# HGRN2 in-block score levels: both directions' keys gathered into one stationary tile per level, with the order on Act, PE and DVE rearranged to match

A Trainium2 kernel in raw Bass, reviewed for correctness before it was run.

## The reference

~~~python
import math
import jax, jax.numpy as jnp
from jax import lax
import numpy as np
D_MODEL = 1024
BATCH = 1
SEQ = 512
DEPTH = 2
N_MIXERS = 2
N_HGRN_LAYERS = (DEPTH + 1) // 2
N_HYENA_LAYERS = DEPTH // 2
HG_EXPAND = 128
HG_HEADS = D_MODEL // HG_EXPAND
HG_DK = HG_EXPAND
HG_DV = D_MODEL // HG_HEADS
HG_CHUNK = 64
HY_SHORT_CONV = 3
HY_FILTER_WIDTH = 64
HY_FILTER_INNER = 2
HY_EMB_DIM = 33
HY_BANDS = (HY_EMB_DIM - 1) // 2
HY_MAX_DECAY = math.log(1e-2) / 0.3
HY_MIN_DECAY = math.log(1e-2) / 1.5
D_FF = 4 * D_MODEL
NORM_EPS = 1e-6
kernel_name = "hybrid_hgrn2_hyena_adaln_encoder"
def rms_norm(x, g):
    xf = x.astype(jnp.float32)
    y = xf * lax.rsqrt(jnp.mean(xf * xf, axis=-1, keepdims=True) + NORM_EPS)
    return (y * g.astype(jnp.float32)).astype(x.dtype)
def adaln_params(c, w, b):
    m = jax.nn.silu(c) @ w + b
    shift, scale, gate = jnp.split(m[:, None, :], 3, axis=-1)
    return shift, scale, gate
def gla_chunk_scan(q, k, v, log_f):
    n, L, H, DK = q.shape
    DV = v.shape[-1]
    C = HG_CHUNK
    nc = L // C
    def to_chunks(a):
        return a.reshape(n, nc, C, H, a.shape[-1]).transpose(1, 0, 3, 2, 4)
    qc, kc, vc, gc = to_chunks(q), to_chunks(k), to_chunks(v), to_chunks(log_f)
    bc = jnp.cumsum(gc, axis=-2)
    lower = jnp.tril(jnp.ones((C, C), dtype=bool))[:, :, None]
    def step(S, inp):
        qt, kt, vt, bt = inp
        rel = bt[:, :, :, None, :] - bt[:, :, None, :, :]
        decay = jnp.where(lower, jnp.exp(jnp.where(lower, rel, 0.0)), 0.0)
        attn = jnp.einsum('nhtd,nhsd,nhtsd->nhts', qt, kt, decay)
        o = (jnp.einsum('nhts,nhsv->nhtv', attn, vt)
             + jnp.einsum('nhtd,nhdv->nhtv', qt * jnp.exp(bt), S))
        b_end = bt[:, :, -1:, :]
        S = (jnp.exp(b_end[:, :, 0, :])[..., None] * S
             + jnp.einsum('nhsd,nhsv->nhdv', kt * jnp.exp(b_end - bt), vt))
        return S, o
    S0 = jnp.zeros((n, H, DK, DV), jnp.float32)
    _, o = lax.scan(step, S0, (qc, kc, vc, bc))
    return o.transpose(1, 0, 3, 2, 4).reshape(n, L, H, DV)
def hgrn2_mixer(h, w_in, lower_bound, norm_g, w_out):
    B, L, _ = h.shape
    proj = (h @ w_in).astype(jnp.float32)
    q, i, z_fwd, z_bwd, gate = jnp.split(proj, 5, axis=-1)
    q = jax.nn.silu(q)
    z = jnp.stack([z_fwd, z_bwd], axis=0)
    lb = lower_bound.astype(jnp.float32)[:, None, None, :]
    log_f = jnp.log(lb + (1.0 - lb) * jax.nn.sigmoid(z))
    k = (1.0 - lb) * jax.nn.sigmoid(-z)
    q2 = jnp.concatenate([q, q[:, ::-1]], axis=0)
    v2 = jnp.concatenate([i, i[:, ::-1]], axis=0)
    k2 = jnp.concatenate([k[0], k[1][:, ::-1]], axis=0)
    g2 = jnp.concatenate([log_f[0], log_f[1][:, ::-1]], axis=0)
    heads = lambda a: a.reshape(2 * B, L, HG_HEADS, -1)
    o = gla_chunk_scan(heads(q2), heads(k2), heads(v2), heads(g2))
    o = o[:B] + o[B:, ::-1]
    o = o * lax.rsqrt(jnp.mean(o * o, axis=-1, keepdims=True) + NORM_EPS)
    o = o * norm_g.astype(jnp.float32) * jax.nn.silu(gate.reshape(B, L, HG_HEADS, HG_DV))
    return (o.reshape(B, L, D_MODEL) @ w_out.astype(jnp.float32)).astype(h.dtype)
def short_conv_centred(u, w, b):
    up = jnp.pad(u, ((0, 0), (1, 1), (0, 0)))
    return up[:, :-2] * w[0] + up[:, 1:-1] * w[1] + up[:, 2:] * w[2] + b
def hyena_filter(L, w_in, w_mid, b, freq, w_out):
    f32 = jnp.float32
    t = jnp.linspace(0.0, 1.0, L, dtype=f32)[:, None]
    bands = jnp.linspace(1e-4, HY_BANDS - 1.0, HY_BANDS, dtype=f32)
    ang = (2.0 * math.pi / L) * jnp.arange(L, dtype=f32)[:, None] * bands
    emb = jnp.concatenate([t, jnp.cos(ang), -jnp.sin(ang)], axis=-1)
    freq = freq.astype(f32)
    b = b.astype(f32)
    hdn = jnp.sin(freq * (emb @ w_in.astype(f32) + b[0]))
    for m in range(HY_FILTER_INNER):
        hdn = jnp.sin(freq * (hdn @ w_mid[m].astype(f32) + b[m + 1]))
    hf = (hdn @ w_out.astype(f32)).reshape(L, 2, D_MODEL)
    deltas = jnp.abs(jnp.linspace(HY_MIN_DECAY, HY_MAX_DECAY, D_MODEL, dtype=f32))
    hf = hf * jnp.exp(-t * deltas)[:, None, :]
    h_fwd, h_bwd = hf[:, 0], hf[:, 1]
    return jnp.concatenate([h_fwd, jnp.zeros((1, D_MODEL), f32), h_bwd[:0:-1]], axis=0)
def hyena_mixer(h, w_in, b_in, conv_w, conv_b, f_w_in, f_w_mid, f_b, f_freq, f_w_out, skip, w_out):
    B, L, _ = h.shape
    u = short_conv_centred(h @ w_in + b_in, conv_w, conv_b)
    x0, x1, v = jnp.split(u, 3, axis=-1)
    z = (x1 * v).astype(jnp.float32)
    filt = hyena_filter(L, f_w_in, f_w_mid, f_b, f_freq, f_w_out)
    zf = jnp.fft.rfft(z, n=2 * L, axis=1)
    hf = jnp.fft.rfft(filt, axis=0)
    y = jnp.fft.irfft(zf * hf[None], n=2 * L, axis=1)[:, :L]
    y = y + skip.astype(jnp.float32) * z
    y = (x0.astype(jnp.float32) * y).astype(h.dtype)
    return y @ w_out
def setup_inputs(seed: int = 0) -> dict:
    key = jax.random.key(seed)
    ks = jax.random.split(key, 24)
    D, NA, NB, W = D_MODEL, N_HGRN_LAYERS, N_HYENA_LAYERS, HY_FILTER_WIDTH
    nrm = lambda k, s: jax.random.normal(k, s, jnp.float32)
    return {
        "x": nrm(ks[0], (BATCH, SEQ, D)),
        "c": nrm(ks[1], (BATCH, D)),
        "ada_w": nrm(ks[2], (DEPTH, 2, D, 3 * D)) * (0.5 * D ** -0.5),
        "ada_b": nrm(ks[3], (DEPTH, 2, 3 * D)) * 0.02,
        "norm_g": 1.0 + 0.02 * nrm(ks[4], (DEPTH, 2, D)),
        "hg_w_in": nrm(ks[5], (NA, D, 5 * D)) * D ** -0.5,
        "hg_lower_bounds": nrm(ks[6], (2, NA, D)) * 0.1,
        "hg_norm_g": 1.0 + 0.02 * nrm(ks[7], (NA, HG_DV)),
        "hg_w_out": nrm(ks[8], (NA, D, D)) * D ** -0.5,
        "hy_w_in": nrm(ks[9], (NB, D, 3 * D)) * D ** -0.5,
        "hy_b_in": nrm(ks[10], (NB, 3 * D)) * 0.02,
        "hy_conv_w": nrm(ks[11], (NB, HY_SHORT_CONV, 3 * D)) * HY_SHORT_CONV ** -0.5,
        "hy_conv_b": nrm(ks[12], (NB, 3 * D)) * 0.02,
        "hy_filt_w_in": nrm(ks[13], (NB, HY_EMB_DIM, W)) * HY_EMB_DIM ** -0.5,
        "hy_filt_w_mid": nrm(ks[14], (NB, HY_FILTER_INNER, W, W)) * W ** -0.5,
        "hy_filt_b": nrm(ks[15], (NB, HY_FILTER_INNER + 1, W)) * 0.1,
        "hy_filt_freq": 1.0 + 0.1 * nrm(ks[16], (NB, W)),
        "hy_filt_w_out": nrm(ks[17], (NB, W, 2 * D)) * (0.05 * W ** -0.5),
        "hy_skip": nrm(ks[18], (NB, D)),
        "hy_w_out": nrm(ks[19], (NB, D, D)) * D ** -0.5,
        "mlp_w1": nrm(ks[20], (DEPTH, D, D_FF)) * D ** -0.5,
        "mlp_w2": nrm(ks[21], (DEPTH, D_FF, D)) * D_FF ** -0.5,
        "final_g": 1.0 + 0.02 * nrm(ks[22], (D,)),
    }
def reference(x, c, ada_w, ada_b, norm_g, hg_w_in, hg_lower_bounds, hg_norm_g, hg_w_out,
              hy_w_in, hy_b_in, hy_conv_w, hy_conv_b, hy_filt_w_in, hy_filt_w_mid, hy_filt_b,
              hy_filt_freq, hy_filt_w_out, hy_skip, hy_w_out, mlp_w1, mlp_w2, final_g):
    lbs = jax.nn.softmax(hg_lower_bounds.astype(jnp.float32), axis=1)
    lbs = jnp.cumsum(lbs, axis=1) - lbs[:, :1]
    for i in range(DEPTH):
        j = i // N_MIXERS
        shift, scale, gate = adaln_params(c, ada_w[i, 0], ada_b[i, 0])
        hn = rms_norm(x, norm_g[i, 0]) * (1.0 + scale) + shift
        if i % N_MIXERS == 0:
            mix = hgrn2_mixer(hn, hg_w_in[j], lbs[:, j], hg_norm_g[j], hg_w_out[j])
        else:
            mix = hyena_mixer(hn, hy_w_in[j], hy_b_in[j], hy_conv_w[j], hy_conv_b[j],
                              hy_filt_w_in[j], hy_filt_w_mid[j], hy_filt_b[j], hy_filt_freq[j],
                              hy_filt_w_out[j], hy_skip[j], hy_w_out[j])
        x = x + gate * mix
        shift, scale, gate = adaln_params(c, ada_w[i, 1], ada_b[i, 1])
        hn = rms_norm(x, norm_g[i, 1]) * (1.0 + scale) + shift
        x = x + gate * (jnp.square(jax.nn.relu(hn @ mlp_w1[i])) @ mlp_w2[i])
    return rms_norm(x, final_g)
_drawn_inputs = setup_inputs
def setup_inputs(seed=0):
    import zlib
    import numpy as np
    out = dict(_drawn_inputs(seed))
    spreads = {}
    factors = {'norm_g': 3.208,
     'hg_norm_g': 8.0,
     'hy_b_in': 5.838,
     'hy_conv_b': 5.377,
     'hy_filt_freq': 5.112,
     'final_g': 2.834}
    for name, (base, spread) in spreads.items():
        noise = np.random.default_rng([zlib.crc32(name.encode()), seed]).standard_normal(out[name].shape)
        drawn = base * np.exp(spread * noise) if base else spread * noise
        out[name] = __import__('jax').numpy.asarray(drawn.astype(out[name].dtype))
    for name, factor in factors.items():
        out[name] = (out[name] * factor).astype(out[name].dtype)
    return out
~~~

## The kernel before

This version passed the check below.

Parts that the change does not touch are left out, as marked.

~~~python
import math
from contextlib import ExitStack
import numpy as np
import concourse.bass as bass
from concourse import mybir
F32 = mybir.dt.float32
F32R = mybir.dt.float32r
U8 = mybir.dt.uint8
ALU = mybir.AluOpType
ACT = mybir.ActivationFunctionType
P = 128
D = 1024
L = 512
KT = D // P
TT = L // P
HEADS = 8
D_FF = 4 * D
CHUNKS = D_FF // D
EPS = 1e-6
FW = 64
EMB = 33
BANDS = (EMB - 1) // 2
LEVELS = [1 << n for n in range(7)]
GROUPS = 4
GC = D // GROUPS
FT = L // 4 // P * 2
S_HG_IN = 0
S_HG_OUT = S_HG_IN + 5 * HEADS
S_MLP0 = S_HG_OUT + KT
S_HY_IN = S_MLP0 + 16 * CHUNKS
S_HY_OUT = S_HY_IN + 6 * GROUPS
S_MLP1 = S_HY_OUT + KT
N_SLABS = S_MLP1 + 16 * CHUNKS
STAGE_SLOTS = 6
HY_ORDER = ((1, 0), (2, 0), (1, 1), (2, 1), (0, 0), (0, 1))
TOKEN_TILES = [0, 256, 1, 257]
A_C, A_ADA_B = 0, 8
B_NORM_G, B_FINAL_G, B_LOWER, B_HEAD_G = 0, 32, 40, 56
TWO_PI_HIGH = 6.28125
TWO_PI_LOW = 2.0 * math.pi - TWO_PI_HIGH
ROUNDER = 12582912.0
class At:
# ... lines 43 to 56 left out
    def v(self):
        return self.c if self.i is None or self.k == 0 else self.i * self.k + self.c
def view(tile, offset, *dims):
    whole = tile[:]
    return bass.AP(tensor=whole.tensor, offset=offset, ap=[list(whole.ap[0])] + [list(d) for d in dims])
# ... lines 62 to 87 left out
def hybrid_encoder(nc, x, c, ada_w, ada_b, norm_g, hg_w_in, hg_lower_bounds, hg_norm_g, hg_w_out,
# ... lines 89 to 91 left out
    spectrum = nc.dram_tensor("filter_spectrum", (GROUPS, P, 2, 4, GC), F32, kind="Internal").ap()
    with ExitStack() as ctx:
        def sb(name, shape, dt=F32, stack=ctx):
            return stack.enter_context(nc.sbuf_tensor(name, shape, dt))
        def sem(name):
            return ctx.enter_context(nc.semaphore(name))
        bank = [ctx.enter_context(nc.psum_tensor(f"bank{b}", [P, 512], F32)) for b in range(8)]
# ... lines 99 to 126 left out
        with ExitStack() as st:
            x_nat = stage[:, 0:4].rearrange("p t k n -> p t (k n)")
            rows_a = sb("rows_a", [104, P], stack=st)
            rows_b = sb("rows_b", [57, P], stack=st)
# ... lines 131 to 138 left out
            taps_tmp = sb("taps_tmp", [FW, L], stack=st)
            hidden, angle, turns = sum_sq[0:FW], tmp_b[0:FW], (std[0:FW], taps_tmp[:])
            rates = sq[:].rearrange("p a n -> p (a n)")
            minus_t = sb("minus_t", [P, 4], stack=st)
            skip_row = sb("skip_row", [1, D], stack=st)
            taps0 = tmp_b[0:1].rearrange("p a n -> p (a n)")
            decay = stage[:, 4:6].rearrange("p t k n -> p t (k n)")
            taps = sb("taps", [P, 2, 4, D], stack=st)
            tab_s = sb("tab_s", [P, 4, 2, 256], stack=st)
            even_s = tmp_a
            h_out = sb("h_out", [P, 4, L], stack=st)
            ada_w0 = sb("ada_w0", [P, 4, D], stack=st)
            ada_acc0 = sb("ada_acc0", [P, 2, D], stack=st)
        h_hi = sb("h_hi", [P, KT, L], F32R)
        h_lo = sb("h_lo", [P, KT, L], F32R)
        with ExitStack() as st:
            KK = [sb(f"KK{b}", [P, 2, L], stack=st) for b in range(2)]
            QQ = [sb(f"QQ{b}", [P, 2, L], stack=st) for b in range(2)]
            gates = sb("gates", [P, 3, L], stack=st)
            own = sb("own", [P, L], stack=st)
            values = [sb(f"values{b}", [P, TT, P], stack=st) for b in range(2)]
            out_gate = sb("out_gate", [P, L], stack=st)
            block_gates = {h: sb(f"block_gates{h}", [P, 3, L // h], stack=st) for h in LEVELS[1:] + [128]}
            scores = sb("scores", [P, TT, L], stack=st)
            q_sig, g_sig = sq[:, 0], sq[:, 1]
            q_silu = sb("q_silu", [P, L], stack=st)
            i_T = sb("i_T", [P, L], stack=st)
            f_pos = sb("f_pos", [P, L], stack=st)
            f_neg = sb("f_neg", [P, L], stack=st)
            mask = sb("mask", [P, len(LEVELS), P], U8, stack=st)
            ada_w1 = sb("ada_w1", [P, 2, D], stack=st)
            ada_acc1 = sb("ada_acc1", [P, 1, D], stack=st)
        with ExitStack() as st:
            ada_w2 = sb("ada_w2", [P, 8, D], stack=st)
            ada_acc2 = sb("ada_acc2", [P, 2, D], stack=st)
        with ExitStack() as st:
            tab_f = sb("tab_f", [P, 4, 2, 256], stack=st)
# ... lines 176 to 182 left out
            H = [sb(f"H{b}", [P, 4, GC], stack=st) for b in range(2)]
            ZH = sb("ZH", [P, 4, GC], stack=st)
            even_z = std[:].rearrange("p (a n) -> p a n", a=2)
            Z = tmp_a[:].rearrange("p b (a n) -> p (b a) n", a=2)
            Y = sq[:].rearrange("p b (a n) -> p (b a) n", a=2)
            folded = sb("folded", [P, 2, 2, 2, GC], stack=st)
        with ExitStack() as st:
            o_nat = sb("o_nat", [P, TT, D], stack=st)
        weight_landed = [sem(f"weight_landed{j}") for j in range(STAGE_SLOTS)]
        weight_cast, weight_split = sem("weight_cast"), sem("weight_split")
        half_done, slab_done = sem("half_done"), sem("slab_done")
        evicted = [sem("evicted_even"), sem("evicted_odd")]
        sq_ready, sum_ready, mean_ready, std_ready, rstd_ready, rstd_spread = map(sem, (
            "sq_ready", "sum_ready", "mean_ready", "std_ready", "rstd_ready", "rstd_spread"))
        scaled_ready, a_hi_ready, a_lo_ready, final_ready = map(sem, (
            "scaled_ready", "a_hi_ready", "a_lo_ready", "final_ready"))
        relu_sq_ready, h_hi_ready, h_lo_ready = map(sem, ("relu_sq_ready", "h_hi_ready", "h_lo_ready"))
        ada_landed = [sem(f"ada_landed{n}") for n in range(8)]
        ada_summed, ada_columns, mod_ready, gain_ready = map(sem, (
            "ada_summed", "ada_columns", "mod_ready", "gain_ready"))
        consts_set, rows_landed, ident_landed, x_landed, filt_landed = map(sem, (
            "consts_set", "rows_landed", "ident_landed", "x_landed", "filt_landed"))
        rows_turned, params_ready, c_sig_ready, c_silu_ready = map(sem, (
            "rows_turned", "params_ready", "c_sig_ready", "c_silu_ready"))
        lb_step, lb_exp = sem("lb_step"), sem("lb_exp")
        x_turned, x_ready = sem("x_turned"), sem("x_ready")
        w_even_ready, pre_sine, angle_step, hidden_ready = map(sem, (
            "w_even_ready", "pre_sine", "angle_step", "hidden_ready"))
        taps_raw, decay_ready, taps_ready, tap0_step = map(sem, (
            "taps_raw", "decay_ready", "taps_ready", "tap0_step"))
        spec_parts, spec_even, spec_ready, spec_stored = map(sem, (
            "spec_parts", "spec_even", "spec_ready", "spec_stored"))
        q_sig_ready, q_ready, i_turned, values_ready = map(sem, (
            "q_sig_ready", "q_ready", "i_turned", "values_ready"))
        f_pos_ready, gate_ready, key_ready, query_ready, own_ready = map(sem, (
            "f_pos_ready", "gate_ready", "key_ready", "query_ready", "own_ready"))
        g_sig_ready, own_sum_ready = sem("g_sig_ready"), sem("own_sum_ready")
        level_scores, diag_scores, level_keys, level_queries, level_gates = map(sem, (
            "level_scores", "diag_scores", "level_keys", "level_queries", "level_gates"))
        far_scores, far_copied, mixed, mixed_sq, head_mean, head_std, head_rstd, head_spread = map(sem, (
            "far_scores", "far_copied", "mixed", "mixed_sq", "head_mean", "head_std", "head_rstd", "head_spread"))
        normed_ready, gated_ready, o_hi_ready, o_lo_ready = map(sem, (
            "normed_ready", "gated_ready", "o_hi_ready", "o_lo_ready"))
        mask_landed, mask_set = sem("mask_landed"), sem("mask_set")
        tables_landed, H_landed0, H_landed1, pad_set, group_ready = map(sem, (
            "tables_landed", "H_landed0", "H_landed1", "pad_set", "group_ready"))
        conv_step, z_ready, z_turned, z_t_ready = map(sem, ("conv_step", "z_ready", "z_turned", "z_t_ready"))
        z_parts, z_even, Z_ready, ZH_ready, Y_ready, folded_ready = map(sem, (
            "z_parts", "z_even", "Z_ready", "ZH_ready", "Y_ready", "folded_ready"))
        y_ready, y_gated, y_hi_ready, y_lo_ready = map(sem, ("y_ready", "y_gated", "y_hi_ready", "y_lo_ready"))
        o_turned, o_copied, stored = map(sem, ("o_turned", "o_copied", "stored"))
        hg_in, hy_in = hg_w_in[0], hy_w_in[0]
        def columns(w, first):
            return w[:, first:first + P].rearrange("(k p) n -> p k n", p=P)
        block = ctx.enter_context(nc.Block())
        @block.sync
        def _(sp):
# ... lines 240 to 260 left out
            ):
                sp.dma_start(dst, src).then_inc(filt_landed, 16)
            def load_ada(q, buffer, first):
                m, third, k = q // 24, q // 8 % 3, q % 8
                slots = buffer[:].shape[1]
                if q >= first + slots:
                    sp.wait_ge(ada_summed, q - slots + 1)
                src = ada_w[m // 2, m % 2, k * P:(k + 1) * P, third * D:(third + 1) * D]
                sp.dma_start(buffer[:, (q - first) % slots], src).then_inc(ada_landed[q % 8], 16)
            def load_slab(s, slot, src, wait=None):
                if wait is not None:
                    sp.wait_ge(weight_split, 2 * wait)
                sp.dma_start(stage[:, slot], src).then_inc(weight_landed[slot], 16)
            for q in range(4):
                load_ada(q, ada_w0, 0)
# ... lines 276 to 303 left out
            def mlp(i, s0, with_ada):
                for ch in range(CHUNKS):
                    for n in range(16):
# ... lines 307 to 313 left out
                        load_slab(s, n % 4, src, s - 3)
            sp.wait_ge(o_lo_ready, HEADS)
            sp.wait_ge(ada_columns, 6)
            mlp(0, S_MLP0, True)
# ... lines 318 to 375 left out
        def _(pe):
# ... lines 377 to 423 left out
            def norm_mean(m):
                pe.wait_ge(sum_ready, 8 * (m + 1))
                if m == 1:
                    pe.wait_ge(gated_ready, HEADS)
                if m:
                    pe.wait_ge(scaled_ready, 8 * m)
# ... lines 430 to 439 left out
            pe.wait_ge(params_ready, 4)
            pe.matmul(bank[4][0:FW], f_w_in[:], embT[:], start=True, stop=True).then_inc(pre_sine, 1)
            def turn_x(k):
                if k == 0:
# ... lines 444 to 450 left out
            for m in range(2):
                pe.wait_ge(hidden_ready, m + 1)
                pe.matmul(bank[4][0:FW], f_w_mid[:, m], hidden, start=True, stop=True).then_inc(pre_sine, 1)
                for k in range(4 * m, 4 * m + 4):
                    turn_x(k)
# ... lines 456 to 458 left out
            for j, start in enumerate(TOKEN_TILES):
                for part in range(2):
                    for half in range(2):
                        if n >= 2:
                            pe.wait_ge(taps_ready, n - 1)
                        pe.matmul(bank[4 + n % 2][:], hidden[:, start:start + 255:2],
                                  (w_even[:] if part == 0 else f_w_out[:, 1])[:, half * 512:half * 512 + 512],
                                  start=True, stop=True).then_inc(taps_raw, 1)
                        n += 1
            pe.wait_ge(x_ready, 8)
# ... lines 469 to 488 left out
            pe.wait_ge(spec_ready, 16)
            def turn_values(h):
                pe.wait_ge(evicted[(5 * h + 1) % 2], (5 * h + 1) // 2 + 1)
                if h >= 2:
                    pe.wait_ge(far_copied, 3 * h - 5)
                for t in range(TT):
                    ins = pe.transpose(bank[4][:, t * P:(t + 1) * P], i_T[:, t * P:(t + 1) * P], ident[:])
                ins.then_inc(i_turned, 1)
            def own_scores(h):
                pe.wait_ge(own_ready, h + 1)
                if h:
                    pe.wait_ge(far_copied, 3 * h)
                for t in range(TT):
                    ins = pe.matmul(bank[2][:, t * P:(t + 1) * P], own[:, t * P:(t + 1) * P], ones[:],
                                    start=True, stop=True)
                ins.then_inc(level_scores, 1)
            def level(h, n):
                width = LEVELS[n]
                if n == 0:
                    pe.wait_ge(query_ready, 2 * h + 2)
                    pe.wait_ge(key_ready, 2 * h + 2)
                else:
                    pe.wait_ge(level_keys, 8 * h + n)
                    pe.wait_ge(level_queries, 8 * h + n)
                    pe.wait_ge(diag_scores, 8 * h + n)
                halves = ([2 * width, 64 // width], [1, width])
                for t in range(TT):
                    for back in range(2):
                        at = t * P + (0 if back else width)
                        ins = pe.matmul(view(bank[3 - n % 2], at, *halves), KK[h % 2][:, back, t * P:(t + 1) * P],
                                        view(QQ[h % 2], (1 - back) * L + at, *halves), start=True, stop=True)
                ins.then_inc(level_scores, 1)
            def far_128(h):
                pe.wait_ge(level_keys, 8 * h + 7)
                pe.wait_ge(level_queries, 8 * h + 7)
                pe.wait_ge(values_ready, h + 2 if h + 1 < HEADS else HEADS)
                for n, (s, t, back) in enumerate(((0, 1, 0), (1, 0, 1), (2, 3, 0), (3, 2, 1))):
                    ins = pe.matmul(bank[4][:, n * P:(n + 1) * P], KK[h % 2][:, back, s * P:(s + 1) * P],
                                    QQ[h % 2][:, 1 - back, t * P:(t + 1) * P], start=True, stop=True)
                ins.then_inc(far_scores, 1)
            def far_256(h):
                pe.wait_ge(level_keys, 8 * h + 8)
                pe.wait_ge(level_queries, 8 * h + 8)
                pe.wait_ge(diag_scores, 8 * h + 8)
                for n in range(4):
                    back = n // 2
                    ins = pe.matmul(bank[2 + back][:, n % 2 * 256:n % 2 * 256 + 256],
                                    KK[h % 2][:, back, n * P:(n + 1) * P],
                                    QQ[h % 2][:, 1 - back, (1 - back) * 256:(1 - back) * 256 + 256],
                                    start=True, stop=True)
                    if n % 2:
                        ins.then_inc(far_scores, 1)
            def mix(h):
                pe.wait_ge(far_copied, 3 * h + 3)
                pe.wait_ge(diag_scores, 8 * h + 8)
                if h:
                    pe.wait_ge(normed_ready, h)
                product(bank[5][:], [(values[h % 2][:, t], scores[:, t]) for t in range(TT)]).then_inc(mixed, 1)
            def head_square(h):
                pe.wait_ge(mixed_sq, h + 1)
                if h:
                    pe.wait_ge(gated_ready, h)
                token_means(std, mean_head).then_inc(head_mean, 1)
            def spread_head(h):
                pe.wait_ge(head_rstd, h + 1)
                spread().then_inc(head_spread, 1)
            for g in range(HEADS + 1):
                h = g - 1
                places = {}
                def put(place, work):
                    places.setdefault(place, []).append(work)
                if h >= 0:
                    put(1 if g < HEADS else 0, lambda: own_scores(h))
                    for n in range(7):
                        put(3 * n + 2, lambda n=n: level(h, n))
                    for place, work in ((24, far_128), (27, far_256), (30, mix), (33, head_square), (36, spread_head)):
                        put(place, lambda work=work: work(h))
                if g >= 3 and g % 2:
                    put(0, lambda: ada_column(2 + (g - 3) // 2, ada_acc1[:, 0]))
                if g < HEADS:
                    places.setdefault(19, []).insert(0, lambda: turn_values(g))
                    if g == 0:
                        first_pair(0, a_hi, a_lo, a_hi_ready, a_lo_ready, 0)
                    for j in range(0 if g else 2, 5):
                        slab(5 * g + j, a_hi, a_lo, {k: places.get(8 * j + k, ()) for k in range(KT)})
                else:
                    tiles = [(S_HG_OUT + n, k) for k in range(KT - 1) for n in range(2)]
                    for place in range(40):
                        if place % 2 == 0 and tiles:
                            k_tile(*tiles.pop(0), h_hi, h_lo)
                        for work in places.get(place, ()):
                            work()
            pe.wait_ge(o_hi_ready, HEADS)
            pe.wait_ge(o_lo_ready, HEADS)
            for n in range(2):
                k_tile(S_HG_OUT + n, KT - 1, h_hi, h_lo)
# ... lines 585 to 589 left out
            def mlp(i, s0, with_ada):
                for ch in range(CHUNKS):
                    if ch == 0:
                        first_pair(s0, a_hi, a_lo, a_hi_ready, a_lo_ready, 8 * (2 * i + 1))
                    for n in range(2 if ch == 0 else 0, 8):
                        slab(s0 + 16 * ch + n, a_hi, a_lo)
                        if with_ada and ch and n == 1:
                            ada_column(5 + 2 * ch, ada_acc2[:, 1])
                    first_pair(s0 + 16 * ch + 8, h_hi, h_lo, h_hi_ready, h_lo_ready, 8 * (CHUNKS * i + ch))
                    if with_ada and ch < CHUNKS - 1:
                        ada_column(6 + 2 * ch, ada_acc2[:, 0])
                    for n in range(2, 8):
                        slab(s0 + 16 * ch + 8 + n, h_hi, h_lo)
                norm_mean(2 * i + 2)
            mlp(0, S_MLP0, True)
            def turn_z(g, n):
                pe.wait_ge(z_ready, 2 * g + n + 1)
                if g or n:
                    pe.wait_ge(z_t_ready, 2 * g + n)
                for j, start in enumerate(TOKEN_TILES):
                    ins = pe.transpose(bank[4][:, j * P:(j + 1) * P], z[n][:, start:start + 255:2], ident[:])
                ins.then_inc(z_turned, 1)
            def forward(g, m):
                if m == 0:
                    pe.wait_ge(z_t_ready, 2 * g + 2)
                if g == m == 0:
                    pe.wait_ge(tables_landed, 32)
                if g or m:
                    pe.wait_ge(z_even, 2 * g + m)
                    pe.wait_ge(Z_ready, 2 * (2 * g + m))
# ... lines 620 to 677 left out
        def _(act):
# ... lines 679 to 701 left out
            def take_x(k):
                act.wait_ge(x_turned, k + 1)
                nc.scalar.copy(xT[:, k], bank[2 + k % 2][:]).then_inc(x_ready, 1)
            sine(0)
            for k in range(4):
# ... lines 707 to 720 left out
            for n in range(8):
                act.wait_ge(spec_parts, 4 * (n // 2) + 2 * (n % 2) + 1)
                if n >= 2:
                    act.wait_ge(spec_ready, 2 * (n - 1))
                nc.scalar.copy(even_s[:, n % 2], bank[2 + 2 * (n % 2)][:]).then_inc(spec_even, 1)
                if n % 2:
                    half, m = n // 4, n // 2 % 2
# ... lines 728 to 742 left out
            def value_input(g):
                s = 5 * g + 1
                evict_wait(s)
                if g:
                    act.wait_ge(i_turned, g)
                nc.scalar.copy(i_T[:], bank[s % 2][:]).then_inc(evicted[s % 2], 1)
            def forget_input(g, way):
                s, n = 5 * g + 2 + way, 2 * g + way
                evict_wait(s)
                if n:
                    act.wait_ge(gate_ready, 3 * g + (1 if way else 0))
                    act.wait_ge(key_ready, n)
                run(f_pos[:], bank[s % 2][:], ACT.Sigmoid).then_inc(f_pos_ready, 1)
                run(f_neg[:], bank[s % 2][:], ACT.Sigmoid, scale=-1.0).then_inc(evicted[s % 2], 1)
            def take_values(g):
                act.wait_ge(i_turned, g + 1)
                if g >= 2:
                    act.wait_ge(mixed, g - 1)
                nc.scalar.copy(values[g % 2][:], bank[4][:].rearrange("p (t n) -> p t n", t=TT)).then_inc(
                    values_ready, 1)
            def head_gate(g):
                s = 5 * g + 4
                evict_wait(s)
                if g:
                    act.wait_ge(evicted[(s - 5) % 2], (s - 5) // 2 + 1)
                run(g_sig, bank[s % 2][:], ACT.Sigmoid).then_inc(g_sig_ready, 1)
            def head_far(h):
                act.wait_ge(far_scores, 3 * h + 1)
                if h:
                    act.wait_ge(mixed, h)
                nc.scalar.copy(view(scores, P, [2 * L + 256, 2], [L - P, 2], [1, P]),
                               bank[4][:].rearrange("p (a b n) -> p a b n", a=2, b=2)).then_inc(far_copied, 1)
                for back in range(2):
                    act.wait_ge(far_scores, 3 * h + 2 + back)
                    nc.scalar.copy(view(scores, 256 if back == 0 else 2 * L, [L, 2], [1, 256]),
                                   bank[2 + back][:].rearrange("p (a n) -> p a n", a=2)).then_inc(far_copied, 1)
            def head_square(h):
                act.wait_ge(mixed, h + 1)
                if h:
                    act.wait_ge(head_mean, h)
                run(std[:], bank[5][:], ACT.Square).then_inc(mixed_sq, 1)
            def head_std_cols(h):
                act.wait_ge(head_mean, h + 1)
                if h:
                    act.wait_ge(head_rstd, h)
                run(std_cols[:], bank[7][:, 0:TT], ACT.Sqrt, bias=eps[:, 0:1]).then_inc(head_std, 1)
            def head_split(h):
                act.wait_ge(gated_ready, h + 1)
                nc.scalar.copy(h_hi[:, h], tmp_b[:, h % 2]).then_inc(o_hi_ready, 1)
            for g in range(HEADS + 1):
                if g < HEADS:
                    query_input(g)
                    value_input(g)
                    forget_input(g, 0)
                    take_values(g)
                if g:
                    head_far(g - 1)
                    head_square(g - 1)
                if g < HEADS:
                    forget_input(g, 1)
                if g:
                    head_std_cols(g - 1)
                    head_split(g - 1)
                if g < HEADS:
                    head_gate(g)
            def norm(m, s0):
                for n in range(KT):
                    s = s0 + n
                    act.wait_ge(evicted[s % 2], s // 2 + 1)
                    square_x(m, n)
                norm_std(m)
                if m < 4:
# ... lines 815 to 831 left out
            def take_z(g, n):
                act.wait_ge(z_turned, 2 * g + n + 1)
                if g >= 2:
                    act.wait_ge(z_parts, 4 * (g - 1))
                nc.scalar.copy(z_t[g % 2][:, :, n * P:(n + 1) * P],
                               bank[4][:].rearrange("p (j n) -> p j n", j=4)).then_inc(z_t_ready, 1)
            def even_part(h, m):
                act.wait_ge(z_parts, 2 * (2 * h + m) + 1)
                if h or m:
                    act.wait_ge(Z_ready, 2 * (2 * h + m))
                nc.scalar.copy(even_z, bank[2][:].rearrange("p (a n) -> p a n", a=2)).then_inc(z_even, 1)
            def y_high(h, n):
                act.wait_ge(y_gated, 2 * h + n + 1)
                nc.scalar.copy(h_hi[:, 2 * h + n], tmp_b[:, n]).then_inc(y_hi_ready, 1)
            act.wait_ge(pad_set, 3)
            for g in range(GROUPS + 1):
# ... lines 848 to 880 left out
        def _(dve):
            tt, ts, stt = nc.vector.tensor_tensor, nc.vector.tensor_scalar, nc.vector.scalar_tensor_tensor
            def ada_piece(q, buffer, acc, first):
                c, k = q // 8, q % 8
                slots, accs = buffer[:].shape[1], acc[:].shape[1]
# ... lines 886 to 1028 left out
            def q_input(g):
# ... lines 1030 to 1032 left out
                dve.wait_ge(evicted[s % 2], s // 2 + 1)
            def gate_input(g, way):
                s, b, col = 5 * g + 2 + way, g % 2, 8 * way + g
                if way == 0 and g >= 2:
                    dve.wait_ge(far_scores, 3 * (g - 1))
                    dve.wait_ge(level_scores, 8 * (g - 1))
                dve.wait_ge(f_pos_ready, 2 * g + way + 1)
                for place in ((1,) if way == 0 else (0, 2)):
                    ts(gates[:, place], f_pos[:], one_m_lb[:, col:col + 1], lb[:, col:col + 1], ALU.mult,
                       ALU.add).then_inc(gate_ready, 1)
                dve.wait_ge(evicted[s % 2], s // 2 + 1)
                ts(KK[b][:, way], f_neg[:], one_m_lb[:, col:col + 1], None, ALU.mult).then_inc(key_ready, 1)
                dve.wait_ge(gate_ready, 3 * g + (1 if way == 0 else 3))
                tt(QQ[b][:, 1 - way], q_silu[:], gates[:, 1 if way == 0 else 0],
                   ALU.mult).then_inc(query_ready, 1)
            def own_input(g):
                b = g % 2
                dve.wait_ge(key_ready, 2 * g + 2)
                tt(tmp_a[:, 0], KK[b][:, 0], KK[b][:, 1], ALU.add).then_inc(own_sum_ready, 1)
                dve.wait_ge(own_sum_ready, g + 1)
                if g:
                    dve.wait_ge(level_scores, 8 * g - 7)
                tt(own[:], q_silu[:], tmp_a[:, 0], ALU.mult).then_inc(own_ready, 1)
            def gate_output(g):
                s = 5 * g + 4
                dve.wait_ge(g_sig_ready, g + 1)
                stt(out=out_gate[:], in0=bank[s % 2][:], scalar=p_b[:, B_HEAD_G:B_HEAD_G + 1], in1=g_sig,
                    op0=ALU.mult, op1=ALU.mult).then_inc(evicted[s % 2], 1)
                dve.wait_ge(evicted[s % 2], s // 2 + 1)
            diag = view(scores, 0, [L + P, TT], [1, P])
            def take_level(h, n):
                dve.wait_ge(level_scores, 8 * h + n + 1)
                if n == 0:
                    if h:
                        dve.wait_ge(mixed, h)
                    ins = nc.vector.tensor_copy(diag, bank[2][:].rearrange("p (t n) -> p t n", t=TT))
                else:
                    dve.wait_ge(diag_scores, 8 * h + n)
                    m = view(mask, (n - 1) * P, [0, TT], [1, P])
                    ins = nc.vector.copy_predicated(diag, m,
                                                    bank[3 - (n - 1) % 2][:].rearrange("p (t n) -> p t n", t=TT))
                ins.then_inc(diag_scores, 1)
            def carry(h, n):
                b = h % 2
                width = 1 << n
                blocks = L // width
                t = gates if n == 0 else block_gates[width]
                if n:
                    dve.wait_ge(level_gates, 7 * h + n)
                    dve.wait_ge(level_keys, 8 * h + n)
                    dve.wait_ge(level_queries, 8 * h + n)
                if n == 7:
                    dve.wait_ge(far_scores, 3 * h + 1)
                else:
                    dve.wait_ge(level_scores, 8 * h + n + 2)
                dims = ([2 * width, 256 // width], [L + width, 2], [1, width])
                gate_dims = ([2, 256 // width], [blocks - 1, 2], [0, width])
                tt(view(KK[b], 0, *dims), view(KK[b], 0, *dims), view(t, blocks + 1, *gate_dims),
                   ALU.mult).then_inc(level_keys, 1)
                tt(view(QQ[b], 0, *dims), view(QQ[b], 0, *dims), view(t, 1, *gate_dims),
                   ALU.mult).then_inc(level_queries, 1)
                if n < 7:
                    tt(block_gates[2 * width][:], t[:, :, 0:blocks:2], t[:, :, 1:blocks:2],
                       ALU.mult).then_inc(level_gates, 1)
            def head_output(h, g):
                dve.wait_ge(mixed_sq, h + 1)
                tt(tmp_a[:, 1], bank[5][:], out_gate[:], ALU.mult).then_inc(normed_ready, 1)
                dve.wait_ge(head_std, h + 1)
                nc.vector.reciprocal(rstd_cols[:], std_cols[:]).then_inc(head_rstd, 1)
                if g < HEADS:
                    gate_input(g, 1)
                    own_input(g)
                dve.wait_ge(normed_ready, h + 1)
                dve.wait_ge(head_spread, h + 1)
                tt(tmp_b[:, h % 2], tmp_a[:, 1], bank[7][:], ALU.mult).then_inc(gated_ready, 1)
                dve.wait_ge(gated_ready, h + 1)
                if g < HEADS:
                    gate_output(g)
                dve.wait_ge(o_hi_ready, h + 1)
# ... lines 1112 to 1114 left out
            nc.vector.tensor_copy(mask[:].rearrange("p l n -> p (l n)"),
                                  scores[:, 0:2].rearrange("p a n -> p (a n)")[:, 0:len(LEVELS) * P]).then_inc(
                mask_set, 1)
            dve.wait_ge(mask_set, 1)
            for g in range(HEADS + 1):
                h = g - 1
                if h < 0:
                    q_input(g)
                    gate_input(g, 0)
                    gate_input(g, 1)
                    own_input(g)
                    gate_output(g)
                    continue
                if g >= 3 and g % 2:
                    take_mod(2 + (g - 3) // 2)
                for n in range(8):
                    if n:
                        carry(h, n - 1)
                    take_level(h, n)
                    if n == 2 and g < HEADS:
                        q_input(g)
                    if n in (3, 4, 5, 7):
                        ada_piece(16 + 4 * h + (3, 4, 5, 7).index(n), ada_w1, ada_acc1, 16)
                    if n == 6 and g < HEADS:
                        gate_input(g, 0)
                carry(h, 7)
                head_output(h, g)
            def residual(m, s, n):
                dve.wait_ge(slab_done, s + 1)
                stt(out=xT[:, n], in0=bank[s % 2][:], scalar=mod[:, m, 16 + n:17 + n], in1=xT[:, n],
                    op0=ALU.mult, op1=ALU.add).then_inc(evicted[s % 2], 1)
            def norm(m, gate, s0):
                for n in range(KT):
                    residual(gate, s0 + n, n)
                    if n:
                        add_square(m, n - 1)
                    if m == 1 and n == 3:
                        take_mod(5)
                add_square(m, 7)
                norm_rstd(m)
                if m < 4:
                    norm_apply(m)
            norm(1, 0, S_HG_OUT)
            def mlp(i, s0, with_ada):
                for ch in range(CHUNKS):
                    for n in range(8):
# ... lines 1161 to 1166 left out
                        tt(h_lo[:, n], tmp_b[:, n % 2], h_hi[:, n].bitcast(F32), ALU.subtract).then_inc(h_lo_ready, 1)
                        if with_ada and ch and n == 2:
                            take_mod(5 + 2 * ch)
                        if with_ada and ch < CHUNKS - 1:
                            ada_piece(48 + 16 * ch + n, ada_w2, ada_acc2, 48)
                    for n in range(8):
                        residual(2 * i + 1, s0 + 16 * ch + 8 + n, n)
                        if ch == CHUNKS - 1 and n:
                            add_square(2 * i + 2, n - 1)
                        if with_ada and ch < CHUNKS - 1:
                            if n == 2:
                                take_mod(6 + 2 * ch)
# ... lines 1179 to 1182 left out
                if m < 4:
                    norm_apply(m)
            mlp(0, S_MLP0, True)
            for seg in range(3):
                nc.vector.memset(view(padded[seg], 0, [L + 1, 2]), 0.0).then_inc(pad_set, 1)
            def convolve(g, j):
                s = S_HY_IN + 6 * g + j
# ... lines 1190 to 1232 left out
            def gate_y(h, n):
                dve.wait_ge(y_ready, 2 * h + n + 1)
                by_parity = [[1, 2], [2, 256]]
                tt(view(tmp_b, n * L, *by_parity), bank[5 + n][:].rearrange("p (a n) -> p a n", a=2),
                   view(x0, n * L, *by_parity), ALU.mult).then_inc(y_gated, 1)
            def low_y(h, n):
                dve.wait_ge(y_gated, 2 * h + n + 1)
# ... lines 1240 to 1242 left out
            for g in range(GROUPS + 1):
                h = g - 1
                if g < GROUPS:
                    nc.vector.tensor_copy(group_params[g % 2][:],
                                          view(p_c, 2 * g, [24, 5], [8, 3], [1, 2])).then_inc(group_ready, 1)
                    dve.wait_ge(group_ready, g + 1)
                    convolve(g, 0)
# ... lines 1250 to 1280 left out
INPUTS = ["x", "c", "ada_w", "ada_b", "norm_g", "hg_w_in", "hg_lower_bounds", "hg_norm_g", "hg_w_out",
          "hy_w_in", "hy_b_in", "hy_conv_w", "hy_conv_b", "hy_filt_w_in", "hy_filt_w_mid", "hy_filt_b",
          "hy_filt_freq", "hy_filt_w_out", "hy_skip", "hy_w_out", "mlp_w1", "mlp_w2", "final_g"]
def kernel(**inputs):
# ... lines 1285 to 1292 left out
    tensors = [nc.dram_tensor(n, a.shape, mybir.dt.from_np(a.dtype), kind="ExternalInput").ap()
               for n, a in arrays.items()]
    out = nc.dram_tensor("out", (1, L, D), F32, kind="ExternalOutput").ap()
# ... lines 1296 to 1299 left out
~~~

## The change

At each of the seven levels inside a 128-token tile, only the forward keys of the first half-blocks and the backward keys of the second half-blocks are needed. Act now copies these into one 512-column buffer, `joined`, so PE runs one 128-column matmul per tile instead of two of 64 columns with different weights. The two alternating buffers lie in the sixth weight staging slot. DVE can carry the keys to the next level once the copy is done, while PE is still reading the queries, and some Act, DVE and PE work moves to fit the new chain.

~~~diff
--- before.py
+++ after.py
@@ -153,8 +153,9 @@
         h_lo = sb("h_lo", [P, KT, L], F32R)
         with ExitStack() as st:
             KK = [sb(f"KK{b}", [P, 2, L], stack=st) for b in range(2)]
             QQ = [sb(f"QQ{b}", [P, 2, L], stack=st) for b in range(2)]
+            joined = [stage[:, 5, 4 * b:4 * b + 4].rearrange("p k n -> p (k n)") for b in range(2)]
             gates = sb("gates", [P, 3, L], stack=st)
             own = sb("own", [P, L], stack=st)
             values = [sb(f"values{b}", [P, TT, P], stack=st) for b in range(2)]
             out_gate = sb("out_gate", [P, L], stack=st)
@@ -215,9 +216,9 @@
         q_sig_ready, q_ready, i_turned, values_ready = map(sem, (
             "q_sig_ready", "q_ready", "i_turned", "values_ready"))
         f_pos_ready, gate_ready, key_ready, query_ready, own_ready = map(sem, (
             "f_pos_ready", "gate_ready", "key_ready", "query_ready", "own_ready"))
-        g_sig_ready, own_sum_ready = sem("g_sig_ready"), sem("own_sum_ready")
+        g_sig_ready, own_sum_ready, keys_joined = map(sem, ("g_sig_ready", "own_sum_ready", "keys_joined"))
         level_scores, diag_scores, level_keys, level_queries, level_gates = map(sem, (
             "level_scores", "diag_scores", "level_keys", "level_queries", "level_gates"))
         far_scores, far_copied, mixed, mixed_sq, head_mean, head_std, head_rstd, head_spread = map(sem, (
             "far_scores", "far_copied", "mixed", "mixed_sq", "head_mean", "head_std", "head_rstd", "head_spread"))
@@ -503,21 +504,18 @@
                                     start=True, stop=True)
                 ins.then_inc(level_scores, 1)
             def level(h, n):
                 width = LEVELS[n]
+                pe.wait_ge(keys_joined, 7 * h + n + 1)
                 if n == 0:
                     pe.wait_ge(query_ready, 2 * h + 2)
-                    pe.wait_ge(key_ready, 2 * h + 2)
                 else:
-                    pe.wait_ge(level_keys, 8 * h + n)
                     pe.wait_ge(level_queries, 8 * h + n)
                     pe.wait_ge(diag_scores, 8 * h + n)
-                halves = ([2 * width, 64 // width], [1, width])
                 for t in range(TT):
-                    for back in range(2):
-                        at = t * P + (0 if back else width)
-                        ins = pe.matmul(view(bank[3 - n % 2], at, *halves), KK[h % 2][:, back, t * P:(t + 1) * P],
-                                        view(QQ[h % 2], (1 - back) * L + at, *halves), start=True, stop=True)
+                    queries = view(QQ[h % 2], L + t * P, [2 * width, 64 // width], [width - L, 2], [1, width])
+                    ins = pe.matmul(bank[3 - n % 2][:, t * P:(t + 1) * P], joined[n % 2][:, t * P:(t + 1) * P],
+                                    queries, start=True, stop=True)
                 ins.then_inc(level_scores, 1)
             def far_128(h):
                 pe.wait_ge(level_keys, 8 * h + 7)
                 pe.wait_ge(level_queries, 8 * h + 7)
@@ -560,9 +558,9 @@
                 if h >= 0:
                     put(1 if g < HEADS else 0, lambda: own_scores(h))
                     for n in range(7):
                         put(3 * n + 2, lambda n=n: level(h, n))
-                    for place, work in ((24, far_128), (27, far_256), (30, mix), (33, head_square), (36, spread_head)):
+                    for place, work in ((24, far_128), (28, far_256), (31, mix), (33, head_square), (36, spread_head)):
                         put(place, lambda work=work: work(h))
                 if g >= 3 and g % 2:
                     put(0, lambda: ada_column(2 + (g - 3) // 2, ada_acc1[:, 0]))
                 if g < HEADS:
@@ -788,12 +786,32 @@
                 run(std_cols[:], bank[7][:, 0:TT], ACT.Sqrt, bias=eps[:, 0:1]).then_inc(head_std, 1)
             def head_split(h):
                 act.wait_ge(gated_ready, h + 1)
                 nc.scalar.copy(h_hi[:, h], tmp_b[:, h % 2]).then_inc(o_hi_ready, 1)
+            def join_keys(h, n):
+                if n == 0:
+                    act.wait_ge(key_ready, 2 * h + 2)
+                else:
+                    act.wait_ge(level_keys, 8 * h + n)
+                if h or n >= 2:
+                    act.wait_ge(level_scores, 8 * h + (n if n >= 2 else 0))
+                width = LEVELS[n]
+                nc.scalar.copy(joined[n % 2].rearrange("p (a b n) -> p a b n", b=2, n=width),
+                               view(KK[h % 2], 0, [2 * width, 256 // width], [L + width, 2], [1, width])).then_inc(
+                    keys_joined, 1)
+            def join_levels(g, first, last):
+                if g:
+                    for n in range(first, last):
+                        join_keys(g - 1, n)
             for g in range(HEADS + 1):
+                join_levels(g, 0, 3)
                 if g < HEADS:
                     query_input(g)
+                join_levels(g, 3, 5)
+                if g < HEADS:
                     value_input(g)
+                join_levels(g, 5, 7)
+                if g < HEADS:
                     forget_input(g, 0)
                     take_values(g)
                 if g:
                     head_far(g - 1)
@@ -1083,13 +1101,15 @@
                     dve.wait_ge(level_queries, 8 * h + n)
                 if n == 7:
                     dve.wait_ge(far_scores, 3 * h + 1)
                 else:
-                    dve.wait_ge(level_scores, 8 * h + n + 2)
+                    dve.wait_ge(keys_joined, 7 * h + n + 1)
                 dims = ([2 * width, 256 // width], [L + width, 2], [1, width])
                 gate_dims = ([2, 256 // width], [blocks - 1, 2], [0, width])
                 tt(view(KK[b], 0, *dims), view(KK[b], 0, *dims), view(t, blocks + 1, *gate_dims),
                    ALU.mult).then_inc(level_keys, 1)
+                if n < 7:
+                    dve.wait_ge(level_scores, 8 * h + n + 2)
                 tt(view(QQ[b], 0, *dims), view(QQ[b], 0, *dims), view(t, 1, *gate_dims),
                    ALU.mult).then_inc(level_queries, 1)
                 if n < 7:
                     tt(block_gates[2 * width][:], t[:, :, 0:blocks:2], t[:, :, 1:blocks:2],
@@ -1130,14 +1150,14 @@
                 for n in range(8):
                     if n:
                         carry(h, n - 1)
                     take_level(h, n)
-                    if n == 2 and g < HEADS:
+                    if n == 3 and g < HEADS:
                         q_input(g)
                     if n in (3, 4, 5, 7):
                         ada_piece(16 + 4 * h + (3, 4, 5, 7).index(n), ada_w1, ada_acc1, 16)
-                    if n == 6 and g < HEADS:
-                        gate_input(g, 0)
+                if g < HEADS:
+                    gate_input(g, 0)
                 carry(h, 7)
                 head_output(h, g)
             def residual(m, s, n):
                 dve.wait_ge(slab_done, s + 1)
~~~

## The check

The check is the build for the chip, then a run in the instruction-level simulator with its race detector on. The run must end, and the outputs must be finite and agree with the reference within bounds. The ways it can end:

A. it passes
B. a data race: two accesses to the same memory (SBUF, PSUM or DRAM) that nothing orders, a PSUM bank conflict among them
C. a semaphore race: a wait that different increments can meet, or an increment or clear that is not ordered with a wait and can change what the wait sees
D. deadlock or hang: instructions wait on each other for ever, whether the build finds the cycle, the simulator stops, or the run times out
E. NaN or inf turns up in an output or on the way
F. wrong values: finite, but they differ from the reference by more than the check allows
G. a read of memory that was never written or still holds another tile's data, or an access out of bounds
H. the build refuses the kernel: no space, an operand or instruction that the hardware rules do not allow, or a check of the builder such as low-precision accumulation
I. the chip stops the program with an error

## The review, before the run

**Reuse of `joined`.** Act writes buffer `n % 2`, and PE reads it in `level(h, n)`.
- `level_scores` rises by 8 per head (one own, seven levels), so `level(h, n)` brings it to 8h+n+2.
- For n ≥ 2, `act.wait_ge(level_scores, 8 * h + n)` means `level(h, n-2)` is done. For n = 0 and 1, 8h means the whole previous head is done. Safe.
- `keys_joined` rises by 7 per head, and PE waits for 7h+n+1. Safe.

**KK and QQ.**
- Act reads KK after `key_ready` 2h+2 or `level_keys` 8h+n. DVE overwrites KK only after `keys_joined` 7h+n+1.
- QQ is still guarded by `level_scores` 8h+n+2, now placed before its own multiply.
- At n = 7 the wait on `far_scores` remains. Reuse two heads later is covered by `far_scores, 3 * (g - 1)` and `level_scores, 8 * (g - 1)`, which imply that `far_128`, `far_256` and the joins have finished. Safe.

**Staging slot 5.** `decay` used it earlier, and its readers precede `key_ready`. The MLP uses `n % 4` after `o_lo_ready`. The HGRN loads are not shown. Five slabs per head suggests slots 0 to 4, which leaves a small race risk.

**Deadlock.**
- Slab 5g ends near place 7. Levels 0 and 1, at places 2 and 5, need joins 0 and 1, which Act issues before `query_input`.
- Level 2, at place 8, needs join 2, also before `query_input`. Levels 3 and 4, at 11 and 14, need joins issued before `value_input`. Levels 5 and 6, at 17 and 20, precede `forget_input(g, 0)`.
- `q_input` now follows `take_level(h, 3)`, which needs level 2 at place 8. PE needs that eviction at place 16.
- `gate_input(g, 0)` follows `take_level(h, 7)` and precedes `carry(h, 7)`. `far_128` needs only `carry(h, 6)` and `take_values`. No cycle found.

**PSUM.** `level` still waits for `diag_scores` 8h+n before reusing its bank. Each of the four 128-column outputs is a single started matmul, as in `own_scores`. Nothing accumulates across them.

**Shapes.** `joined` receives 256/width × 2 × width = 512 elements, all written. The query pattern gives 64/width × 2 × width = 128 columns. Its middle step is negative but stays inside QQ. A flat output against a three-dimensional moving operand leaves a little builder risk.

**Indices: the least trusted place.** The old loop gave:
- back = 0: KK row 0, query offset `L + t*P + width`, so QQ row 1 at second halves;
- back = 1: KK row 1, query offset `t*P`, so QQ row 0 at first halves.

`far_128` and `carry` agree: QQ row 1 is the forward query and is carried in second halves.

The new keys are right, since step `[L + width, 2]` from 0 gives row 0 first halves and row 1 second halves. The queries are `view(QQ[h % 2], L + t * P, [2 * width, 64 // width], [width - L, 2], [1, width])`:
- j = 0 is `L + t*P`, so row 1 at first halves;
- j = 1 is `L + t*P + width - L = t*P + width`, so row 0 at second halves.

The direction rows are swapped. The right pattern starts at `t*P` with step `L + width`.

Take width 1, s = 0, t = 1. The score must be k_fwd[0]·q[1]f_fwd[1]. The code forms k_fwd[0]·q[1]f_bwd[1]. For s = 1, t = 0 it pairs a backward key with the forward query.

The mask cannot remove these products. A pair first separated at this level lies in opposite halves, which is exactly what the level must supply. Every off-diagonal score within a 128-token tile is therefore wrong.

**Numerics.** `norm_g` scaled by 3.2 drives the two sets of sigmoid gates far apart, and they are independent. The errors are of the order of the scores themselves. `hg_norm_g` scaled by 8 keeps the mixer large in the residual, so a tolerance will not hide this. All values stay finite.

A 2%, B 4%, C 1%, D 3%, E 1%, F 85%, G 1%, H 3%, I 0%.

Forecast: F

## The result

The version gave wrong values.

~~~text
output 0 (1, 512, 1024): relative error 4.929e-01 (under 2e-2 is asked for); farthest at (0, 175, 511): -2.4780735969543457 for -20.220046997070312
~~~

## The repair

A later version passed the same check. Against the failing version:

~~~diff
--- before.py
+++ after.py
@@ -506,19 +506,19 @@
             def level(h, n):
                 width = LEVELS[n]
                 pe.wait_ge(keys_joined, 7 * h + n + 1)
                 if n == 0:
                     pe.wait_ge(query_ready, 2 * h + 2)
                 else:
                     pe.wait_ge(level_queries, 8 * h + n)
                     pe.wait_ge(diag_scores, 8 * h + n)
                 for t in range(TT):
-                    queries = view(QQ[h % 2], L + t * P, [2 * width, 64 // width], [width - L, 2], [1, width])
+                    queries = view(QQ[h % 2], t * P, [2 * width, 64 // width], [L + width, 2], [1, width])
                     ins = pe.matmul(bank[3 - n % 2][:, t * P:(t + 1) * P], joined[n % 2][:, t * P:(t + 1) * P],
                                     queries, start=True, stop=True)
                 ins.then_inc(level_scores, 1)
             def far_128(h):
                 pe.wait_ge(level_keys, 8 * h + 7)
                 pe.wait_ge(level_queries, 8 * h + 7)
                 pe.wait_ge(values_ready, h + 2 if h + 1 < HEADS else HEADS)
                 for n, (s, t, back) in enumerate(((0, 1, 0), (1, 0, 1), (2, 3, 0), (3, 2, 1))):
                     ins = pe.matmul(bank[4][:, n * P:(n + 1) * P], KK[h % 2][:, back, s * P:(s + 1) * P],
~~~

## Why

The fault is the query pattern in `level`:

`queries = view(QQ[h % 2], L + t * P, [2 * width, 64 // width], [width - L, 2], [1, width])`

`QQ[b]` has shape `[P, 2, L]`, so row 0 starts at offset 0 and row 1 at offset `L` = 512. `gate_input` fills `QQ[b][:, 1 - way]`, so row 1 carries the forward queries and row 0 the backward ones. `KK[b][:, way]` is the other way round: row 0 forward, row 1 backward.

The old loop fixes which halves belong together. For `back` 0 it multiplied `KK` row 0 with `QQ` at `L + t * P + width`, the forward queries of second half-blocks. For `back` 1 it multiplied `KK` row 1 with `QQ` at `t * P`, the backward queries of first half-blocks. `carry` agrees: its `dims` start at 0 and step `L + width`, so it updates `QQ` row 0 in first halves and row 1 in second halves.

The new key gather uses the same `[L + width, 2]` from 0: forward keys in first halves, backward keys in second halves. That is right for the stationary side. The queries must follow the same start and step, because each forward key in a first half meets a forward query in the second half.

Take width 64 and t = 0:
- Wanted columns: offsets 0 to 63 (row 0, first half), then 576 to 639 (row 1, second half).
- The failing pattern starts at 512 and steps 64 - 512 = -448. It gives 512 to 575 (row 1, first half), then 64 to 127 (row 0, second half).

The token order of the output columns is right, but each column carries the other direction's gate product. At width 1 the score for s = 0, t = 1 becomes k_fwd[0]·q[1]·f_bwd[1] in place of k_fwd[0]·q[1]·f_fwd[1].

`take_level` copies the selected entries into `scores` through the mask. The pairs a level must supply lie in opposite halves of a block, which are the wrong products. `mix` multiplies them with the values, and the error passes through the head norm, the output projection and the rest of the network. The reported relative error is 4.929e-01 against a limit of 2e-2. All offsets stay inside a written tile and the waits cover both rows, so no other complaint came first and nothing became infinite.

The repair changes one line: start `t * P` and step `[L + width, 2]`. For width 64 that is 0 and 576, the wanted columns. It cures the arithmetic; no wait, order or buffer changes, so nothing is being silenced.

The rest of the change has nothing to do with the failure. `joined` in staging slot 5, `keys_joined`, the split waits in `carry`, the new `join_levels`, and the moved `q_input`, `gate_input`, `far_256` and `mix` all stand unchanged in the version that passed with the race detector on. `far_128` and `far_256` read the right rows in both versions, and `own_scores` reads neither `KK` nor `QQ`.

The evidence does not show how much of the error each level contributes, since only the final output was compared. The construction of the mask is left out above, so the claim that every off-diagonal score inside a 128-token tile was wrong rests on the structure of the levels.

## On a chip

Yes: a chip should form the same wrong products, and the swap by itself gives it no error to report. This rests on the code's index arithmetic, and on the Trainium skill's SBUF page, by which the later dims of an operand are element steps along one partition; both rows of `QQ` lie in the same partition. It was not run on a chip.

## The review in hindsight

The review named the fault and chose the right letter. The deciding step was to expand both versions of the query address by hand. It wrote the old loop out per `back`, then put j = 0 and j = 1 into the new pattern and found `L + t*P` and `t*P + width`, "The direction rows are swapped." It used `carry` and `far_128` as independent witnesses for which row carries which direction, and it gave the pattern that the repair later used.

It also asked whether the mask could hide the swap, and saw that the wrong products fall on exactly the entries that the level must supply. That moved the finding from a possible oddity to wrong output.

The statement that every off-diagonal score within a tile is wrong goes slightly beyond the printed code, because the mask's construction is left out. The doubt about staging slot 5 was held to a small chance, and the repaired version passed with that buffer in place.

## What to carry to other kernels

When two matmuls over separate halves are merged into one with gathered operands, expand both access patterns to plain offsets for one width and compare them with the old loop, half by half. A key must meet a query of the same direction in the opposite half: here the keys hold the forward direction in first halves, so the queries must hold it in second halves. An in-place update of the same tile, such as `carry` here, is a good witness. A pattern that reads the wrong row of a fully written tile, with waits that cover both rows, can bring no race, no NaN and no refusal, as here; the index arithmetic is then what shows it before a comparison with the reference.
